# A change to a kernel

A Trainium2 kernel in raw Bass. Each change is traced through the code before it is run; then its result is given, and at the end why.

## The inputs

From the reference program:

~~~python
D_MODEL = 1024
BATCH = 1
SEQ = 512
DEPTH = 2
DEC_BATCH = 8
DEC_SEQ = 1
PAST_LEN = 4096
PAGE_SIZE = 128
N_EVEN = (DEPTH + 1) // 2
N_ODD = DEPTH // 2
POOL_WINDOWS = (2, 4, 8, 16)
POOL_GROUPS = len(POOL_WINDOWS)
POOL_WIDTH = D_MODEL // 2
POOL_GW = POOL_WIDTH // POOL_GROUPS
POOL_BUF = max(POOL_WINDOWS) - 1
MLSTM_HEADS = 4
MLSTM_WIDTH = D_MODEL // 2
MLSTM_HEAD_DIM = MLSTM_WIDTH // MLSTM_HEADS
MLSTM_CHUNK = 128
MIX_WIDTH = POOL_WIDTH + MLSTM_WIDTH
IN_AB = POOL_WIDTH + 4 * MLSTM_WIDTH + 2 * MLSTM_HEADS
S5_GROUP_WIDTH = 16
S5_GROUPS = D_MODEL // S5_GROUP_WIDTH
S5_STATE = 64
S5_CHUNK = 128
S5_DT_MIN = 1e-3
S5_DT_MAX = 1e-1
MOE_GROUPS = 4
MOE_EXPERTS_PER_GROUP = 8
MOE_EXPERTS = MOE_GROUPS * MOE_EXPERTS_PER_GROUP
MOE_TOP_K = 2
MOE_HIDDEN = 256
RMS_EPS = 1e-6
kernel_name = 'hybrid_pool_mlstm_s5_hmoe_step'
~~~

The reference program's inputs, by name, type and shape:

~~~text
x_prompt: float32 [1, 512, 1024]
x_sample: float32 [8, 1, 1024]
state_pool: float32 [1, 8, 15, 512]
state_mlstm_c: float32 [1, 8, 4, 128, 128]
state_mlstm_n: float32 [1, 8, 4, 128]
state_mlstm_m: float32 [1, 8, 4]
state_s5_re: float32 [1, 8, 64, 64]
state_s5_im: float32 [1, 8, 64, 64]
norm_mix: float32 [2, 1024]
norm_ffn: float32 [2, 1024]
norm_final: float32 [1024]
w_in_ab: float32 [1, 1024, 2568]
b_gates: float32 [1, 8]
pool_w: float32 [1, 4, 128, 128]
pool_scale: float32 [1, 512]
w_out_ab: float32 [1, 1024, 1024]
s5_lam_re: float32 [1, 64, 64]
s5_lam_im: float32 [1, 64, 64]
s5_log_step: float32 [1, 64]
s5_b_re: float32 [1, 64, 64, 16]
s5_b_im: float32 [1, 64, 64, 16]
s5_c_re: float32 [1, 64, 16, 64]
s5_c_im: float32 [1, 64, 16, 64]
s5_d: float32 [1, 1024]
w_glu: float32 [1, 1024, 2048]
moe_w_group: float32 [2, 1024, 4]
moe_b_group: float32 [2, 4]
moe_w_expert: float32 [2, 1024, 32]
moe_b_expert: float32 [2, 32]
moe_w_gate: float32 [2, 32, 1024, 256]
moe_w_up: float32 [2, 32, 1024, 256]
moe_w_down: float32 [2, 32, 256, 1024]
~~~

## The kernel

This version passes the check below. Parts that the changes do not touch are left out, as marked.

~~~python
from contextlib import ExitStack
from math import pi
import numpy as np
import concourse.bass as bass
from concourse import mybir
F32 = mybir.dt.float32
I32 = mybir.dt.int32
ALU = mybir.AluOpType
ACT = mybir.ActivationFunctionType
AX = mybir.AxisListType.X
P = 128
D = 1024
KC = D // P
SEQ = 512
NS = 8
NT = SEQ + NS
TILES = SEQ // P
ROWS = [P] * TILES + [NS]
HALF = NT // 2
WIDTHS = (2 * P, 2 * P + NS)
H = 4
GU = 64
PAIRS = GU // 2
CW = 16
# ... lines 25 to 28 left out
XSROWS = 32 + NS
E = 32
CAP = 64
ROUNDS = -(-NT // CAP)
EP = E // 2
# ... lines 34 to 51 left out
        at, n = CONST[name]
# ... lines 53 to 75 left out
X_AT = 0
CONST_AT = X_AT + 5 * D
GB_AT = CONST_AT + CONSTS + CONSTS % 2
WR_AT = GB_AT + D
SMALL_AT = WR_AT + 2 * (KC * 36 + 36)
STAGE_AT = SMALL_AT + 2216
SPARE_AT = STAGE_AT + 42920
ARENA = SPARE_AT + 4096
DMA_SCRATCH = 1024
class PsumRing:
    def __init__(self, jobs, full, freed):
        self.jobs, self.full, self.freed = jobs, full, freed
        self.at = {name: n for n, (name, _) in enumerate(jobs)}
        assert len(self.at) == len(jobs)
        seen, self.count = {}, []
        for _, eng in jobs:
# ... lines 92 to 100 left out
        eng.wait_ge(self.full, self.at[name] + 1)
    def wait_emptied(self, eng, *name):
# ... lines 103 to 108 stand in the diff
ROUTED[9:9] = [("tr", 2), ("lg", 2), ("tr", 3), ("lg", 3), ("pos", 2)]
ROUTED += [("tr", 4), ("pos", 3), ("lg", 4), ("pos", 4), ("total", 0)]
# ... lines 111 to 140 left out
def bass_hybrid_step(nc, T):
    ctx = ExitStack()
    with ctx:
        sems = {}
        def sem(name):
            if name not in sems:
                sems[name] = ctx.enter_context(nc.semaphore(name))
            return sems[name]
        arena = ctx.enter_context(nc.sbuf_tensor("arena", [P, ARENA], F32))
# ... lines 150 to 154 left out
        ps = ctx.enter_context(nc.psum_tensor("ps", [P, 8, 512], F32))
        def place(at, *shape, parts=P, base=0):
            n = int(np.prod(shape))
            assert at + n <= ARENA
            a = arena[base:base + parts, at:at + n]
            if len(shape) == 2:
                a = a.rearrange("p (a b) -> p a b", a=shape[0])
            if len(shape) == 3:
                a = a.rearrange("p (a b c) -> p a b c", a=shape[0], b=shape[1])
            if len(shape) == 4:
                a = a.rearrange("p (a b c d) -> p a b c d", a=shape[0], b=shape[1], c=shape[2])
            return a
# ... lines 167 to 175 left out
        ident, before, ones, causal = const("ident"), const("before"), const("ones"), const("causal")
        X = place(X_AT, 5, D)
        GB = place(GB_AT, D)
# ... lines 179 to 186 left out
        ss, var, root, rstd = small(5), small(5), small(5), small(5)
# ... lines 188 to 193 left out
        first, me, hit = small(E), small(E), small(2, E)
# ... lines 195 to 213 left out
        A = STAGE_AT
# ... lines 215 to 273 left out
        PICK = [place(A + at, 5, P) for at in (16768, 41760)]
        HELD = [place(A + at, 5, P) for at in (16128, 7168)]
        HELD_TMP = [place(A + at, P) for at in (16768, 7808)]
        HELD_BY = [place(A + at, 2, 2) for at in (16896, 7936)]
        YE = [[place(A + 17408 + D * b, D) for b in range(2)], [GB, place(A + 7168, D)]]
        YL = [place(A + at, 2, 512) for at in (18432, 7168)]
        YG = [[[place(A + at, D) for at in (D * t, late)] for t, late in enumerate((5120, 6144, 7168, 17408, 14336))],
              [[place(A + at + D * j, D) for j in range(2)] for at in (12288, 14336, 28832, 30880)]]
        YG[1].append([place(A + at, D) for at in (20480, 22528)])
        HB = [[place(A + at, D) for at in (27904, 28928, 24736)], [place(A + 22592, D), place(A + 23616, D), GB]]
        HTB = [[place(at + 1024 * b, KC, P) for b in range(2)] for at in (A + 25824, A + 16384)]
        CIN = [place(A + 20224 + 512 * n, PAIRS, CW) for n in range(2)]
        VR = [place(at, 2, L, CW) for at in (A + 21248, A + 19456)]
# ... lines 287 to 293 left out
        S5_AT = A + 21760
        BBR, BBI = place(S5_AT, PAIRS, CW), place(S5_AT + 512, PAIRS, CW)
        sp_ = [place(S5_AT + 1024 + 32 * n, PAIRS) for n in range(20)]
        PWR, PWI = place(S5_AT + 1664, PAIRS, L + 1), place(S5_AT + 1952, PAIRS, L + 1)
# ... lines 298 to 311 stand in the diff
        HR, HI = place(A, PAIRS, SC), place(A + 2304, PAIRS, SC)
# ... lines 313 to 322 left out
        H0R, H0I = place(S5_AT + 1664, PAIRS * NS), place(S5_AT + 1920, PAIRS * NS)
# ... lines 324 to 341 left out
        def tile_rows(a, i):
            return a[0:ROWS[i], i, :]
# ... lines 344 to 352 left out
        def every_fourth(x, i):
            return x.rearrange("(m i) d -> i m d", i=TILES)[i]
        def first_slots(step, g, l, k):
# ... lines 356 to 358 left out
            scale = rstd[0:n, t:t + 1].unsqueeze(1).broadcast_to((n, 2, 2))
# ... lines 360 to 363 left out
                step(g.tensor_tensor(out, hot, spread(by[:, j], CAP), ALU.mult))
# ... lines 365 to 378 stand in the diff
        for l in range(2):
# ... lines 380 to 398 left out
        def last_slot(k):
            b = (0, 2, 6, 4, 0)[k]
            return ps[:, b:b + 2, :]
        @block.sync
        def _(sp):
            def load(dst, src, name):
                sp.dma_start(dst, src).then_inc(sem(name), 16)
# ... lines 406 to 427 left out
            sp.dma_start(kv[:, :, 0:KZERO], KZ).then_inc(sem("kz_out"), 16)
            for n in range(10):
# ... lines 430 to 447 left out
                if n in (5, 7):
                    width = 2 * NT * D // P // 10
                    zeros = KZ.rearrange("p k n -> p (k n)")[:, 0:width].unsqueeze(1).broadcast_to((P, 10, width))
# ... lines 451 to 457 stand in the diff
            load(CS, T["c0"], "states_of_mlstm")
            ring.wait_emptied(sp, "z", 3)
            sp.dma_start(T["pool_p"], UE[:, :, 528 - 15:528]).then_inc(sem("pool_out"), 16)
            sp.dma_start(T["pool_us"], us).then_inc(sem("stored"), 16)
# ... lines 462 to 466 left out
            sp.dma_start(T["n_s"], n0s.rearrange("p h k -> p (h k)")).then_inc(sem("stored"), 16)
            sp.dma_start(T["m_s"], sden[:, 0:H]).then_inc(sem("stored"), 16)
# ... lines 469 to 473 left out
            load(DB, sdd.rearrange("n h -> (n h)").partition_broadcast(P), "states_of_mlstm")
            ring.wait_full(sp, "num", TILES - 1)
            for n in range(2):
# ... lines 477 to 482 stand in the diff
                sp.dma_start(EARLY_WD[c][b], T["w_down"][0][b][p]).then_inc(sem(f"early_wd_{c}"), 16)
            sp.wait_ge(sem("stored"), 16 * 4)
# ... lines 485 to 488 left out
            sp.dma_start(T["c_s"], CS).then_inc(sem("stored"), 16)
            sp.wait_ge(sem("mlstm_parts"), 1)
            sp.dma_start(T["cn_p"], CN[:, TILES - 1]).then_inc(sem("stored"), 16)
            sp.dma_start(T["m_p"], mrun[:, TILES:TILES + 1]).then_inc(sem("stored"), 16)
            def load_first(l, e, lap):
                sp.dma_start(GU0[l][lap], T["w_gu"][l][bass.ds(e, 1)].rearrange("e p k n -> p (e k) n")
                             ).then_inc(sem(f"gu0_in_{l}_{lap}"), 16)
            def load_gate_up(l, e, i, s):
                sp.dma_start(WGU[l][i][s], T["w_gu"][l][bass.ds(e, 1)].rearrange("e p k n -> p (e k) n")
                             ).then_inc(sem(f"wgu_in_{l}_{i}_{s}"), 16)
            def load_down(l, p, i, b):
                sp.dma_start(WD[l][i][b], T["w_down"][l][b][bass.ds(p, 1)].rearrange("j p k n -> p (j k) n")
                             ).then_inc(sem(f"wd_in_{l}_{i if l else b}"), 16)
            def experts(l):
                def turns(r):
                    def pair(p, i, lap, first=True):
                        n = 2 * p + E * r
                        for s in range(2):
                            if i + s:
                                sp.wait_ge(sem(f"gu_done_{l}"), n + s + 1)
                                load_gate_up(l, 2 * (p + SLOTS[l]) + s, i, s)
                            elif first:
                                sp.wait_ge(sem(f"gu_done_{l}"), n + 1)
# ... lines 512 to 515 left out
                    if not isinstance(r, int):
                        sp.wait_ge(sem(f"combined_{l}"), r + 4)
                        sp.wait_ge(sem(f"h_{2 * l + 2}"), 5)
                        if l == 0:
                            sp.wait_ge(sem("pads_ready"), 3)
# ... lines 521 to 530 left out
                    if l == 0 and isinstance(r, int):
                        sp.wait_ge(sem("gu_done_0"), 1)
                        load_first(0, 4, 0)
                        for p in (0, 1):
                            sp.wait_ge(sem("gu_done_0"), 2 * p + 2)
# ... lines 536 to 539 left out
                            sp.wait_ge(sem("gu_done_0"), 2 * p + 3)
                            load_first(0, 2 * p + 6, 1 - p)
                        sp.wait_ge(sem("gu_done_0"), 6)
# ... lines 543 to 546 left out
                        for p in (3, 4):
                            sp.wait_ge(sem("gu_done_0"), 2 * p + 1)
# ... lines 549 to 559 left out
                    else:
                        with sp.Fori(0, 2) as k:
                            for q in range(6):
# ... lines 563 to 579 stand in the diff
                    with sp.Fori(1, ROUNDS) as r:
                        with sp.If(n > r * CAP):
# ... lines 582 to 588 stand in the diff
            for b in range(2):
# ... lines 590 to 604 left out
            sp.wait_ge(sem("tables_out"), 80)
# ... lines 606 to 617 stand in the diff
            sp.wait_ge(sem("h_2"), 5)
# ... lines 619 to 629 left out
            sp.dma_start(T["s5_p"], HEND).then_inc(sem("stored"), 16)
            sp.dma_start(T["s5_sr"], SHR).then_inc(sem("stored"), 16)
            sp.dma_start(T["s5_si"], SHI).then_inc(sem("stored"), 16)
# ... lines 633 to 652 left out
            sp.wait_ge(sem("h_out"), 160)
# ... lines 654 to 664 stand in the diff
        def _(pe):
# ... lines 666 to 674 left out
            for l in range(2):
                pe.sem_inc(sem(f"xt_done_{l}"), 4)
# ... lines 677 to 931 left out
            def experts(l):
                def turns(r):
# ... lines 934 to 975 left out
                    def pair(p, half, i, lap, follows=True, turn=0, k=0, build=False):
# ... lines 977 to 1001 left out
                            mm.then_inc(sem("picks_by_pe"), 1)
# ... lines 1003 to 1007 left out
                        if build:
                            for q in range(2):
                                pe.wait_ge(sem("v_ready"), 2 * p - 12 + q + 1)
                                pe.wait_ge(sem("m_copied"), 2 * p - 12 + q + 1)
# ... lines 1012 to 1038 left out
                    else:
# ... lines 1040 to 1042 left out
                        if isinstance(r, int):
                            pe.wait_ge(sem("most_ready"), l + 1)
                            most_rows = pe.value_load(most[0:1, l:l + 1], min_val=0, max_val=NT)
# ... lines 1046 to 1077 stand in the diff
                    pe.wait_ge(sem(f"combined_{l}"), 5)
                    if l == 0:
                        pe.wait_ge(sem("m_copied"), EP + 2)
                    pe.wait_ge(sem(f"y_ready_{l}"), E + 2)
                n = turns(0)
                with pe.If(n > CAP):
# ... lines 1084 to 1087 left out
                    if l == 0:
                        pe.wait_ge(sem("pads_ready"), 4)
# ... lines 1090 to 1100 left out
            pe.wait_ge(sem("pads_ready"), 2)
# ... lines 1102 to 1117 left out
            pe.wait_ge(sem("pads_ready"), 3)
# ... lines 1119 to 1121 left out
            pe.wait_ge(sem("h_2"), 5)
# ... lines 1123 to 1230 left out
        def roots_before(n):
            return 5 * n
        def tile_squares(act, n, i, junk, k=None):
            nc.scalar.activation(junk, X[:, i, :], ACT.Square, accum_out=ss[:, i:i + 1]).then_inc(sem("squares"), 1)
            act.wait_ge(sem("squares"), 5 * n + (i if k is None else k) + 1)
        def tile_variance(dve, n, i, k):
            dve.wait_ge(sem("squares"), 5 * n + k + 1)
            nc.vector.tensor_scalar(var[:, i:i + 1], ss[:, i:i + 1], 1.0 / D, EPS, ALU.mult, ALU.add
                                    ).then_inc(sem("var_ready"), 1)
        def tile_root(act, n, i, k):
            act.wait_ge(sem("var_ready"), roots_before(n) + k + 1)
            nc.scalar.activation(root[:, i:i + 1], var[:, i:i + 1], ACT.Sqrt).then_inc(sem("root_ready"), 1)
        def tile_recip(dve, step, n, i, k):
            dve.wait_ge(sem("root_ready"), roots_before(n) + k + 1)
            step(nc.vector.reciprocal(rstd[:, i:i + 1], root[:, i:i + 1]))
        def tile_scale(dve, n, i, out):
            dve.wait_ge(sem("norm_in"), 8 * n + 16)
# ... lines 1248 to 1250 left out
        def cmul(tt, outr, outi, ar_, ai_, br_, bi_, x1, x2, sign=1):
# ... lines 1252 to 1269 left out
        def _(act):
            a = nc.scalar
            chain = [0]
            def step(ins):
                chain[0] += 1
                ins.then_inc(sem("act_steps"), 1)
                act.wait_ge(sem("act_steps"), chain[0])
# ... lines 1277 to 1299 left out
            def z_out(n, dst, func=ACT.Copy, scale=1.0):
                take(act, "z", n)
                src = slot("z", n)
                for b in range(2):
                    step(a.activation(in_time(dst, b), src[:, b, 0:2 * P].rearrange("p (i m) -> p i m", i=2), func,
                                      scale=scale))
# ... lines 1306 to 1342 left out
            for g in range(4):
                take(act, "pw", g)
                src, first = slot("pw", g), HALF // TILES
# ... lines 1346 to 1352 left out
            def make_bd(q, step):
# ... lines 1354 to 1360 left out
                ins.then_inc(sem("pads_ready"), 1)
            def clear_pad(step):
# ... lines 1363 to 1371 stand in the diff
                    act.wait_ge(sem("x_tile"), 10 * l + k + 1)
                    if k == 2 and l == 0:
                        act.wait_ge(sem("s5_by_pool"), 2)
                    if k == 3:
                        act.wait_ge(sem("h_out"), 80 * l + 32)
                    tile_squares(act, n, ORDER[k], HB[l][k % 3], k)
                def turned(k):
                    act.wait_ge(sem("routed"), routed(l, "tr", k))
                    m = ROWS[ORDER[k]]
                    a.copy(HTB[l][k % 2][:, :, 0:m],
                           role(l, ROWS_ROLE).rearrange("p b (k n) -> p (b k) n", n=P)[:, :, 0:m]
                           ).then_inc(sem("tr_copied"), 1)
# ... lines 1384 to 1390 stand in the diff
                def look_at(k):
                    squares(k)
# ... lines 1393 to 1395 left out
                if l:
                    act.wait_ge(sem("stored"), 16 * 10)
# ... lines 1398 to 1422 left out
                for b in range(2):
                    act.wait_ge(sem("first_rows"), 2 * l + b + 1)
                    a.copy(XG[l][0][:, 512 * b:512 * b + 512], main_slot(l, 0)[:, b, :]).then_inc(sem("first_copied"), 1)
            def experts(l):
                def turns(r):
# ... lines 1428 to 1430 left out
                    def pair(p, last=False):
                        n = 2 * p + E * r
                        for s in range(2):
                            act.wait_ge(sem(f"gu_done_{l}"), n + s + 1)
                            act.wait_ge(sem(f"act_ready_{l}"), n + 2)
                            a.activation(SIL[l][s], ps[:, 2 + s, 0:P], ACT.Silu).then_inc(sem(f"silu_{l}"), 1)
                        if last:
                            act.wait_ge(sem("picks_by_pe"), 6 * l + 1)
                            step(a.copy(PICK[l][:, 0:4].rearrange("p t n -> p (t n)"), ps[:, 0, :]))
                            a.copy(PICK[l][:, 4], pick_slot(4)).then_inc(sem("picks_by_act"), 1)
                            act.wait_ge(sem(f"y_out_{l}_1"), 112)
# ... lines 1442 to 1455 left out
                if l == 0:
                    act.wait_ge(sem("g_ready"), EP)
                    act.wait_ge(sem("v_ready"), EP)
                    act.wait_ge(sem("m_turned"), EP + 2)
# ... lines 1460 to 1472 stand in the diff
                            turns(r)
                    act.wait_ge(sem(f"rounds_done_{l}"), 1)
                    for t in range(5):
                        a.activation(JUNK[l], X[:, t, :], ACT.Square, accum_out=ss[:, t:t + 1]
                                     ).then_inc(sem(f"rounds_done_{l}"), 1)
                        act.wait_ge(sem(f"rounds_done_{l}"), t + 2)
                    act.wait_ge(sem(f"rounds_done_{l}"), 7)
                    a.activation(root, var, ACT.Sqrt).then_inc(sem(f"rounds_done_{l}"), 1)
                    act.wait_ge(sem(f"rounds_done_{l}"), 14)
                    if l == 0:
                        done = [14]
                        def again(ins):
                            done[0] += 1
                            ins.then_inc(sem(f"rounds_done_{l}"), 1)
                            act.wait_ge(sem(f"rounds_done_{l}"), done[0])
# ... lines 1488 to 1564 left out
        def _(dve):
            v = nc.vector
            chain = [0]
            def step(ins):
                chain[0] += 1
                ins.then_inc(sem("dve_steps"), 1)
                dve.wait_ge(sem("dve_steps"), chain[0])
            def tt(out, a, b, op):
                step(v.tensor_tensor(out, a, b, op))
# ... lines 1574 to 1580 left out
            dve.sem_inc(sem("m_copied"), 2)
# ... lines 1582 to 1661 left out
            dve.wait_ge(sem("rows_in"), 32)
# ... lines 1663 to 1665 left out
            dve.wait_ge(sem("rows_in"), 32)
# ... lines 1667 to 1695 left out
                            dve.wait_ge(sem("kz_out"), 48)
# ... lines 1697 to 1797 left out
            def recip(l, k):
# ... lines 1799 to 1805 stand in the diff
                i = ORDER[k]
                dve.wait_ge(sem("routed"), routed(0, "main", k))
                n = ROWS[i]
# ... lines 1809 to 1903 left out
            def experts(l):
                def lists_again(r):
# ... lines 1906 to 1926 left out
                    held, _ = rows_of_lists(l, ps[:, 0, 0:E], nstep)
# ... lines 1928 to 1934 left out
                def turns(r):
# ... lines 1936 to 1951 left out
                        dve.sem_inc(sem("v_ready"), 1)
                    def pair(p, k, half, follows, last=False, build=False):
# ... lines 1954 to 1983 left out
                        if build:
                            for h in range(2):
                                dve.wait_ge(sem("m_turned"), 2 * p - 12 + h + 3)
                                v.tensor_copy(M[:, bass.ds(4 * p - 24 + 2 * h, 2)].rearrange("p j r n -> p j (r n)"),
                                              turned_slot(h)).then_inc(sem("m_copied"), 1)
# ... lines 1989 to 2013 left out
                    if isinstance(r, int):
                        dve.wait_ge(sem("most_ready"), l + 1)
                        most_rows = dve.value_load(most[0:1, l:l + 1], min_val=0, max_val=NT)
                    pair(E // 2 - 2, E // 4 - 1, 0, True)
# ... lines 2018 to 2059 stand in the diff
                        dve.wait_ge(sem(f"more_in_{l}"), 160 * r)
                        dve.sem_inc(sem("marks"), 1)
                        dve.sem_inc(sem(f"combined_{l}"), 1)
                n = turns(0)
                with dve.If(n > CAP):
# ... lines 2065 to 2067 left out
                    dve.sem_inc(sem(f"rounds_done_{l}"), 1)
                    dve.wait_ge(sem(f"rounds_done_{l}"), 6)
                    v.tensor_scalar(var, ss, 1.0 / D, EPS, ALU.mult, ALU.add).then_inc(sem(f"rounds_done_{l}"), 1)
                    dve.wait_ge(sem(f"rounds_done_{l}"), 8)
# ... lines 2072 to 2082 stand in the diff
            experts(0)
            take(dve, "us")
# ... lines 2085 to 2185 left out
        def _(pool):
            g_ = nc.gpsimd
            chain = [0]
            def step(ins):
                chain[0] += 1
                ins.then_inc(sem("pool_steps"), 1)
                pool.wait_ge(sem("pool_steps"), chain[0])
# ... lines 2193 to 2196 left out
            def tt(out, a, b, op):
                step(g_.tensor_tensor(out, a, b, op))
# ... lines 2199 to 2246 left out
            for g in range(4):
# ... lines 2248 to 2255 left out
                ramp = const("ramp")[:, CW * g:CW * g + CW]
                step(g_.tensor_tensor(other[:, CW:2 * CW], src[:, CW:2 * CW], ramp, ALU.mult))
                step(g_.tensor_tensor(DT[:, g, 0:SEQ], other[:, CW:528], UE[:, g, CW:528], ALU.subtract))
# ... lines 2259 to 2265 stand in the diff
            step(g_.memset(PWI[:, :, 0], 0.0))
            for j in range(1, L + 1):
# ... lines 2268 to 2272 left out
            def experts(l):
# ... lines 2274 to 2278 left out
                pool.wait_ge(sem("kz_out"), 48)
                pool.wait_ge(sem("h_out"), 80 * l + 80)
                def matrices(q):
# ... lines 2282 to 2295 left out
                    pool.sem_inc(sem("g_ready"), 1)
                def turns(r):
                    pool.wait_ge(sem(f"lists_{l}"), 3 * r + 2)
                    pool.sem_inc(sem("marks"), 1)
                    def gather(p, half):
                        t = p + 16 * r
                        now = idx_now[:, half:half + 1]
                        pool.wait_ge(sem(f"xt_done_{l}"), 2 * t + 2)
# ... lines 2304 to 2307 left out
                        g_.indirect_dma_start(out=XG[l][half], out_offset=None, in_=hd,
# ... lines 2309 to 2321 stand in the diff
                                              ).then_inc(sem(f"y_out_{l}_{half}"), 16)
# ... lines 2323 to 2329 left out
                    pool.wait_ge(sem(f"lists_{l}"), 3 * r + 3)
# ... lines 2331 to 2337 stand in the diff
                        most_rows = pool.value_load(most[0:1, l:l + 1], min_val=0, max_val=NT)
                    if l == 0 and isinstance(r, int):
# ... lines 2340 to 2354 left out
                    else:
                        with pool.Fori(0, EP // 2 - 2) as k:
                            for p, half in ((2 * k + 1, 1), (2 * k + 2, 0)):
                                scatter(p - 1, 1 - half)
                                gather(p + 2, half)
# ... lines 2360 to 2366 stand in the diff
                            pool.wait_ge(sem(f"y_out_{l}_{s}"), 128 * r + 128 - 16 * s)
# ... lines 2368 to 2382 left out
                with pool.If(n > CAP):
                    if l == 0:
                        pool.wait_ge(sem("pads_ready"), 3)
# ... lines 2386 to 2388 left out
                    pool.wait_ge(sem(f"rounds_done_{l}"), 14)
            experts(0)
            pool.wait_ge(sem("xt_done_0"), E + 4)
# ... lines 2392 to 2405 left out
            def last_states(half):
# ... lines 2407 to 2410 left out
                for end, a_, b_, op in ((HEND[:, 0, prs], x, y, ALU.subtract), (HEND[:, 1, prs], y, x, ALU.add)):
                    tt(end, a_, tc, ALU.mult)
# ... lines 2413 to 2419 stand in the diff
                tt(SHT, y, spread(lbi, NS), ALU.mult)
                tt(o, o, SHT, op)
            pool.wait_ge(sem("h_2"), 5)
# ... lines 2423 to 2445 left out
def kernel(**inputs):
# ... lines 2447 to 2451 left out
    def rep(a):
        return np.broadcast_to(a, (P,) + a.shape)
    def groups(a):
        a = a.reshape((PAIRS, P) + a.shape[2:])
        return a.swapaxes(0, 1)
# ... lines 2457 to 2460 left out
    gu = np.concatenate([gate[..., 0:P], up[..., 0:P], gate[..., P:], up[..., P:]], axis=-1)
    gu = gu.reshape(2, E, KC, P, 512).transpose(0, 1, 3, 2, 4)
    down = n["moe_w_down"].reshape(2, EP, 4, P, 2, 512).transpose(0, 4, 1, 3, 2, 5)
# ... lines 2464 to 2471 stand in the diff
        w_router=np.stack([kmajor(np.concatenate([n["moe_w_group"][l], n["moe_w_expert"][l]], -1)) for l in range(2)]),
        b_router=np.stack([rep(np.concatenate([n["moe_b_group"][l], n["moe_b_expert"][l]])) for l in range(2)]),
        pool_w=n["pool_w"][0].transpose(1, 0, 2), pool_rows=n["state_pool"][0].reshape(120, 512),
# ... lines 2475 to 2481 left out
        s5_h0r=groups(n["state_s5_re"][0].transpose(1, 2, 0)).reshape(P, -1),
        s5_h0i=groups(n["state_s5_im"][0].transpose(1, 2, 0)).reshape(P, -1),
# ... lines 2484 to 2487 left out
    T, feed = {}, {}
    for k, a in arrays.items():
        feed[f"in_{k}"] = a = np.ascontiguousarray(a)
        T[k] = nc.dram_tensor(f"in_{k}", a.shape, mybir.dt.from_np(a.dtype), kind="ExternalInput").ap()
    for k, s in _OUT.items():
        T[k] = nc.dram_tensor(f"out_{k}", s, F32, kind="ExternalOutput").ap()
    for k, s in _SHAPES.items():
        T[k] = nc.dram_tensor(f"scratch_{k}", s, F32, kind="Internal").ap()
# ... lines 2496 to 2509 left out
~~~

## The check

Each version is built for the chip and then run in the instruction-level simulator with its race detector on. The run must end, and the outputs must be finite and agree with the reference within bounds. A version can fail by a data race, a semaphore race, a deadlock, NaN or inf, wrong values, a read of memory that it has not written, or a refusal by the build. The simulator fills memory that was never written with NaN and refuses most reads of bytes that still belong to an earlier tile.

## Change 1, to the kernel above

~~~diff
--- before.py
+++ after.py
@@ -103,6 +103,7 @@
         n = self.at[name]
         eng.wait_ge(self.freed[self.jobs[n][1]], self.count[n])
 ORDER = (0, 1, 2, TILES, TILES - 1)
+BY_POOL = (1, TILES)
 ROUTED = [("main", 0), ("main", 1), ("main", 2), ("main", 3), ("main", 4)]
 ROUTED[1:1] = [("tr", 0), ("lg", 0)]
 ROUTED[4:4] = [("tr", 1), ("lg", 1), ("pos", 0)]
@@ -298,14 +299,15 @@
         GTMP = place(S5_AT + 2240, 2, L + 1, CW)
         VTMP = place(A + 42144, 2, L, CW)
         BACKR, BACKI = place(S5_AT + 1024 + 320, PAIRS, L), place(S5_AT + 2528, PAIRS, L)
-        DSK = place(S5_AT + 2952, KC)
+        DSK, DNORM = place(S5_AT + 2952, KC), place(S5_AT + 2960, KC)
         BIN = [place(A + 24736 + 512 * n, PAIRS, CW) for n in range(2)]
         BTMP = [place(A + 30016 + 512 * n, PAIRS, CW) for n in range(2)]
+        BNORM = BTMP[1]
         M = place(A + 24736, PAIRS, 2, P)
         GR, GI = place(A + 32928, PAIRS, L + 1, CW), place(A + 37536, PAIRS, L + 1, CW)
         HC = place(A + 32928, 5, D)
         HX = place(A, GU, TILES, CW)
-        HS = place(A + 4096, D)
+        GF = place(A + 8192, D)
         JUNK = [place(A + 5120, D), place(A + 38048, D)]
         PAD = place(A + 12288, GU, 2 * CW, parts=XSROWS)
         U = place(A + 5120, GU, UC)
@@ -365,14 +367,11 @@
             return g.tensor_tensor(HELD[l][0:n, k], HELD[l][0:n, k], HELD_TMP[l][0:n], ALU.add)
         def by_group(a):
             return a.rearrange("p (g c) -> p g c", c=CW)
-        def norm_of_experts(l, t):
-            if l:
-                return X[:, t, :], HC[:, t, :], GB
-            if t == TILES:
-                return X[:, t, :], HS, GB
-            return by_group(X[:, t, :]), HX[:, :, t, :], by_group(GB)
-        def combined_order(l):
-            return range(5) if l else ORDER
+        COMBINED = (0, TILES, 1, 2, TILES - 1)
+        def tile_added(l, t):
+            return 48 * l + 64 if t in BY_POOL else 32 * l + 48
+        def tile_landed(l, t):
+            return 48 * l + 48 if t in BY_POOL else 32 * l + 48
         def pick_slot(t):
             return ps[:, t // 4, P * (t % 4):P * (t % 4) + P]
         ROLES = []
@@ -451,7 +450,6 @@
                     sp.dma_start(yd[(n - 5) // 2].rearrange("t c -> (t c)").rearrange("(p a b) -> p a b", p=P, a=10),
                                  zeros).then_inc(sem("kz_out"), 16)
             sp.wait_ge(sem("h_0"), 5)
-            load(GB, T["norms"][2], "norm_in")
             sp.dma_start(T["pool_s"], T["pool_buf"]).then_inc(sem("stored"), 16)
             sp.wait_ge(sem("w_in_exp"), H + 1)
             sp.wait_ge(sem("pool_mixed"), H)
@@ -477,6 +475,8 @@
                 load(BIN[n], T["s5_cb"][2 + n], "s5_in")
             load(place(S5_AT + 1024, 5 * PAIRS), T["params"], "s5_in")
             load(DSK, T["s5_d"], "s5_in")
+            load(BNORM, T["s5_norm"], "s5_in")
+            load(DNORM, T["s5_norm_d"], "s5_in")
             def early_gate_up(e, c):
                 sp.dma_start(EARLY_GU[c], T["w_gu"][0][e]).then_inc(sem(f"early_gu_{c}"), 16)
             def early_down(p, c, b):
@@ -563,17 +563,22 @@
                                 pair(6 * k + q, q % 3, q // 3)
                         pair(12, 0, 0, first=False)
                 turns(0)
-                if l == 0:
-                    sp.wait_ge(sem(f"gu_done_{l}"), E)
-                    sp.wait_ge(sem(f"xt_done_{l}"), E + 4)
+                if l:
+                    load(GF, T["norms"][1], "norm_in")
+                else:
+                    sp.wait_ge(sem("kz_out"), 48)
+                    sp.wait_ge(sem("v_ready"), EP)
+                    sp.wait_ge(sem("g_ready"), EP)
+                    load(H0R, T["s5_h0r"], "s5_in")
+                    load(H0I, T["s5_h0i"], "s5_in")
+                    sp.wait_ge(sem("gu_done_0"), E)
+                    sp.wait_ge(sem("xt_done_0"), E + 4)
                 sp.wait_ge(sem(f"y_out_{l}_1"), 112)
                 sp.wait_ge(sem(f"y_out_{l}_0"), 128)
-                for k, t in enumerate(combined_order(l)):
+                for t in (TILES, *range(TILES)):
                     for j in range(2):
                         at = NT * j + P * t
                         load(YG[l][t][j][0:ROWS[t]], yd[l][at:at + ROWS[t]], f"tile_in_{t}")
-                    if l and k == 0:
-                        load(GB, T["norms"][4], "norm_in")
                 sp.wait_ge(sem("most_ready"), l + 1)
                 n = sp.value_load(most[0:1, l:l + 1], min_val=0, max_val=NT)
                 with sp.If(n > CAP):
@@ -582,7 +587,7 @@
                             turns(r)
                     if l:
                         sp.wait_ge(sem(f"rounds_done_{l}"), 1)
-                        load(GB, T["norms"][4], "norm_in")
+                        load(GF, T["norms"][1], "norm_in")
                     sp.wait_ge(sem(f"rounds_done_{l}"), 14)
             sp.wait_ge(sem("s5_by_pool"), 2)
             sp.wait_ge(sem("stored"), 16 * 7)
@@ -606,12 +611,8 @@
             sp.wait_ge(sem("down_done_0"), E)
             def load_turns(half):
                 load(TURNS[half], T["turns"].rearrange("p (h n) -> h p n", h=2)[half], "turns_in")
+            sp.wait_ge(sem(f"tile_in_{TILES - 1}"), tile_landed(0, TILES - 1))
             load_turns(0)
-            sp.wait_ge(sem("kz_out"), 48)
-            sp.wait_ge(sem("v_ready"), EP)
-            sp.wait_ge(sem("g_ready"), EP)
-            load(H0R, T["s5_h0r"], "s5_in")
-            load(H0I, T["s5_h0i"], "s5_in")
             sp.wait_ge(sem("s5_parts"), 2)
             sp.dma_start(kv[:, :, KZERO:KROW // 2], KS.rearrange("p n l w -> p n (l w)")).then_inc(sem("taps_out"), 16)
             sp.wait_ge(sem("taps_out"), 16)
@@ -654,11 +655,12 @@
             for b in range(2):
                 load_down(1, 1, 1, b)
             experts(1)
-            for i in range(TILES):
-                sp.wait_ge(sem("h_4"), i + 1)
-                sp.dma_start(every_fourth(T["y"][0:SEQ], i), HC[:, i, :]).then_inc(sem("stored"), 16)
-            sp.wait_ge(sem("h_4"), 5)
-            sp.dma_start(T["y"][SEQ:NT, :], tile_rows(HC, TILES)).then_inc(sem("stored"), 16)
+            for k, i in enumerate(COMBINED):
+                sp.wait_ge(sem("h_4"), k + 1)
+                if i < TILES:
+                    sp.dma_start(every_fourth(T["y"][0:SEQ], i), HC[:, i, :]).then_inc(sem("stored"), 16)
+                else:
+                    sp.dma_start(T["y"][SEQ:NT, :], tile_rows(HC, TILES)).then_inc(sem("stored"), 16)
             sp.wait_ge(sem("pool_out"), 16)
             sp.wait_ge(sem("stored"), 16 * (1 + 1 + 1 + 2 + 2 + 3 + 5))
         @block.tensor
@@ -1046,32 +1048,35 @@
                         for p in range(12, EP):
                             pair(p, p % 2, p % 3, p // 3, follows=p < EP - 1, turn=p // 3 % 2, k=p // 6)
                     if isinstance(r, int):
-                        order = combined_order(l)
                         def stored(k):
-                            t = order[k]
-                            pe.wait_ge(sem(f"tile_in_{t}"), 32 * l + 48)
+                            t = COMBINED[k]
+                            pe.wait_ge(sem(f"tile_in_{t}"), tile_landed(l, t))
                             m = ROWS[t]
                             for b in range(2):
-                                pe.matmul(last_slot(k)[0:m, b, :], ident[0:m, 0:m],
-                                          YG[l][t][1][0:m, 512 * b:512 * b + 512], start=True, stop=False)
-                        def picked(k):
-                            t = order[k]
+                                mm = pe.matmul(last_slot(k)[0:m, b, :], ident[0:m, 0:m],
+                                               YG[l][t][1][0:m, 512 * b:512 * b + 512], start=False, stop=True)
+                            mm.then_inc(sem("picks_by_pe"), 1)
+                        def picked(k, alone):
+                            t = COMBINED[k]
                             m = ROWS[t]
                             for b in range(2):
-                                mm = pe.matmul(last_slot(k)[0:m, b, :], PICK[l][:, t, 0:m], YL[l][:, b], start=False, stop=True)
-                            mm.then_inc(sem("picks_by_pe"), 1)
+                                mm = pe.matmul(last_slot(k)[0:m, b, :], PICK[l][:, t, 0:m], YL[l][:, b], start=True, stop=alone)
+                            if alone:
+                                mm.then_inc(sem("picks_by_pe"), 1)
                         pe.wait_ge(sem("picks_by_act"), 2 * l + 1)
-                        stored(0)
                         pe.wait_ge(sem(f"y_ready_{l}"), E + 2)
                         pe.wait_ge(sem("picks_by_act"), 2 * l + 2)
-                        picked(0)
-                        for k in range(1, 5):
-                            if k == 1 and l == 0:
-                                pe.wait_ge(sem("m_copied"), EP + 2)
-                            if k == 4:
-                                pe.wait_ge(sem(f"combined_{l}"), 1)
-                            stored(k)
-                            picked(k)
+                        picked(0, True)
+                        if l == 0:
+                            pe.wait_ge(sem("m_copied"), EP + 2)
+                        picked(1, True)
+                        picked(2, False)
+                        picked(3, False)
+                        stored(2)
+                        stored(3)
+                        pe.wait_ge(sem(f"combined_{l}"), 1)
+                        picked(4, False)
+                        stored(4)
                         return most_rows
                     pe.wait_ge(sem(f"y_ready_{l}"), E * r + E + 2)
                 def drained():
@@ -1363,9 +1368,10 @@
                 step(a.copy(PAD.rearrange("p g c -> p (g c)"),
                             before[0:XSROWS, 0:1].broadcast_to((XSROWS, 2 * D))))
             def fill_pad(step):
-                rows_ = by_group(HS[0:NS])
-                step(a.copy(PAD[0:NS, :, CW:2 * CW], rows_))
-                a.copy(PAD[XSROWS - NS:XSROWS, :, 0:CW], rows_).then_inc(sem("pads_ready"), 1)
+                rows_ = by_group(X[0:NS, TILES])
+                r = rstd[0:NS, TILES:TILES + 1]
+                step(a.activation(PAD[0:NS, :, CW:2 * CW], rows_, ACT.Copy, scale=r))
+                a.activation(PAD[XSROWS - NS:XSROWS, :, 0:CW], rows_, ACT.Copy, scale=r).then_inc(sem("pads_ready"), 1)
             def router(l, gate):
                 n = 2 * l + 1
                 def squares(k):
@@ -1384,7 +1390,7 @@
                 def normal(k):
                     i = ORDER[k]
                     buf = HB[l][k % 3]
-                    act.wait_ge(sem("root_read"), 5 * l + k + 1)
+                    act.wait_ge(sem("root_read"), 10 * l + k + 1)
                     a.activation(buf, X[:, i], ACT.Copy, scale=rstd[:, i:i + 1]).then_inc(sem("normal_rows"), 1)
                     act.wait_ge(sem("normal_rows"), 5 * l + k + 1)
                     act.dma_start(hd[i * P:i * P + ROWS[i], :], buf[0:ROWS[i]]).then_inc(sem("h_out"), 16)
@@ -1460,13 +1466,32 @@
                     for q in range(2):
                         make_bd(q, step)
                     clear_pad(step)
-                for k, t in enumerate(combined_order(l)):
+                def squares(k):
                     act.wait_ge(sem(f"combined_{l}"), k + 1)
-                    tile_squares(act, 2 * l + 2, t, JUNK[l], k)
-                    tile_root(act, 2 * l + 2, t, k)
+                    tile_squares(act, 2 * l + 2, COMBINED[k], JUNK[l], k)
+                def roots(k):
+                    tile_root(act, 2 * l + 2, COMBINED[k], k)
+                squares(0)
+                squares(1)
+                roots(0)
                 if l == 0:
-                    act.wait_ge(sem("h_2"), 4)
+                    act.wait_ge(sem("root_read"), 5 + 1)
+                    a.activation(HX[:, :, 0, :], by_group(X[:, 0, :]), ACT.Copy, scale=rstd[:, 0:1]).then_inc(sem("h_2"), 1)
+                squares(2)
+                roots(1)
+                if l == 0:
+                    act.wait_ge(sem("root_read"), 5 + 2)
                     fill_pad(step)
+                roots(2)
+                squares(3)
+                roots(3)
+                squares(4)
+                roots(4)
+                if l == 0:
+                    act.wait_ge(sem("root_read"), 5 + 5)
+                    i = TILES - 1
+                    a.activation(HX[:, 0:GU // 2, i, :], by_group(X[:, i, :])[:, 0:GU // 2], ACT.Copy,
+                                 scale=rstd[:, i:i + 1]).then_inc(sem("h_2"), 1)
                 with act.If(n > CAP):
                     with act.Fori(1, ROUNDS) as r:
                         with act.If(n > r * CAP):
@@ -1799,7 +1824,7 @@
                 i = ORDER[k]
                 dve.wait_ge(sem("root_ready"), roots_before(2 * l + 1) + k + 1)
                 v.reciprocal(rstd[:, i:i + 1], root[:, i:i + 1]).then_inc(sem("root_read"), 1)
-                dve.wait_ge(sem("root_read"), 5 * l + k + 1)
+                dve.wait_ge(sem("root_read"), 10 * l + k + 1)
             def variance(l, k):
                 tile_variance(dve, 2 * l + 1, ORDER[k], k)
             def mixed(k):
@@ -2018,42 +2043,63 @@
                     pair(E // 2 - 1, E // 4 - 1, 1, False, isinstance(r, int))
                     if isinstance(r, int):
                         nn_ = 2 * l + 2
-                        order = combined_order(l)
-                        def add_stored(k):
-                            t = order[k]
+                        def add_stored(t, j):
+                            dve.wait_ge(sem(f"tile_in_{t}"), tile_landed(l, t))
+                            step(v.tensor_tensor(X[:, t, :], X[:, t, :], YG[l][t][j], ALU.add))
+                        def add_last(k):
+                            t = COMBINED[k]
                             m = ROWS[t]
-                            dve.wait_ge(sem(f"tile_in_{t}"), 32 * l + 48)
-                            step(v.tensor_tensor(X[0:m, t, :], X[0:m, t, :], YG[l][t][0][0:m], ALU.add))
-                        def add_last(k):
-                            t = order[k]
-                            m = ROWS[t]
+                            dve.wait_ge(sem(f"tile_in_{t}"), tile_added(l, t))
                             dve.wait_ge(sem("picks_by_pe"), 6 * l + k + 2)
                             v.tensor_tensor(X[0:m, t, :], X[0:m, t, :],
                                             last_slot(k).rearrange("p b n -> p (b n)")[0:m], ALU.add
                                             ).then_inc(sem(f"combined_{l}"), 1)
                         def variance(k):
-                            tile_variance(dve, nn_, order[k], k)
-                        def scale(k):
-                            t = order[k]
-                            tile_recip(dve, step, nn_, t, k)
-                            dve.wait_ge(sem(f"combined_{l}"), k + 1)
-                            x, out, g = norm_of_experts(l, t)
-                            v.scalar_tensor_tensor(out, x, rstd[:, t:t + 1], g, ALU.mult,
-                                                   ALU.mult).then_inc(sem(f"h_{nn_}"), 1)
-                        for k in range(3):
-                            add_stored(k)
+                            tile_variance(dve, nn_, COMBINED[k], k)
+                        def recip(k):
+                            t = COMBINED[k]
+                            if l:
+                                tile_recip(dve, step, nn_, t, k)
+                            else:
+                                dve.wait_ge(sem("root_ready"), roots_before(nn_) + k + 1)
+                                v.reciprocal(rstd[:, t:t + 1], root[:, t:t + 1]).then_inc(sem("root_read"), 1)
+                        def scale(k, at=0):
+                            t = COMBINED[k]
+                            if l:
+                                dve.wait_ge(sem(f"combined_{l}"), k + 1)
+                                v.scalar_tensor_tensor(HC[:, t, :], X[:, t, :], rstd[:, t:t + 1], GF, ALU.mult,
+                                                       ALU.mult).then_inc(sem("h_4"), 1)
+                            else:
+                                dve.wait_ge(sem("root_read"), 5 + k + 1)
+                                v.tensor_scalar(HX[:, at:GU, t, :], by_group(X[:, t, :])[:, at:GU], rstd[:, t:t + 1], None,
+                                                ALU.mult).then_inc(sem("h_2"), 1)
+                        add_stored(0, 0)
+                        add_stored(0, 1)
                         add_last(0)
-                        add_stored(3)
                         add_last(1)
                         variance(0)
-                        add_stored(4)
-                        dve.wait_ge(sem("norm_in"), 8 * nn_ + 16)
-                        for k in range(5):
-                            if k < 3:
-                                add_last(k + 2)
-                            if k < 4:
-                                variance(k + 1)
-                            scale(k)
+                        add_last(2)
+                        variance(1)
+                        recip(0)
+                        if l:
+                            dve.wait_ge(sem("norm_in"), 32)
+                            scale(0)
+                        recip(1)
+                        if l:
+                            scale(1)
+                        add_stored(2, 0)
+                        variance(2)
+                        add_last(3)
+                        recip(2)
+                        scale(2)
+                        add_stored(TILES - 1, 0)
+                        variance(3)
+                        add_last(4)
+                        recip(3)
+                        scale(3)
+                        variance(4)
+                        recip(4)
+                        scale(4, GU // 2)
                         dve.wait_ge(sem(f"h_{nn_}"), 5)
                         return most_rows
                     else:
@@ -2072,11 +2118,16 @@
                     v.reciprocal(rstd, root).then_inc(sem(f"rounds_done_{l}"), 1)
                     dve.wait_ge(sem(f"rounds_done_{l}"), 9)
                     if l:
-                        dve.wait_ge(sem("norm_in"), 64)
+                        dve.wait_ge(sem("norm_in"), 48)
                     for t in range(5):
-                        x, out, g = norm_of_experts(l, t)
-                        v.scalar_tensor_tensor(out, x, rstd[:, t:t + 1], g, ALU.mult, ALU.mult
-                                               ).then_inc(sem(f"rounds_done_{l}"), 1)
+                        if l:
+                            ins = v.scalar_tensor_tensor(HC[:, t, :], X[:, t, :], rstd[:, t:t + 1], GF, ALU.mult, ALU.mult)
+                            ins.then_inc(sem(f"rounds_done_{l}"), 1)
+                        elif t < TILES:
+                            ins = v.tensor_scalar(HX[:, :, t, :], by_group(X[:, t, :]), rstd[:, t:t + 1], None, ALU.mult)
+                            ins.then_inc(sem(f"rounds_done_{l}"), 1)
+                        else:
+                            dve.sem_inc(sem(f"rounds_done_{l}"), 1)
                     dve.wait_ge(sem(f"rounds_done_{l}"), 14)
                 dve.sem_inc(sem("x_tile"), 5)
             router(0, mixed)
@@ -2259,7 +2310,10 @@
                 if g == 0:
                     pool.wait_ge(sem("early_parts"), 2)
                 pool.sem_inc(sem("pool_mixed"), 1)
-            pool.wait_ge(sem("s5_in"), 64)
+            pool.wait_ge(sem("s5_in"), 96)
+            for n in range(2):
+                tt(BIN[n], BIN[n], BNORM, ALU.mult)
+            tt(DSK, DSK, DNORM, ALU.mult)
             cmul(tt, BBR, BBI, spread(qr_, CW), spread(qi_, CW), BIN[0], BIN[1], BTMP[0], BTMP[1])
             pool.sem_inc(sem("s5_by_pool"), 1)
             step(g_.memset(PWR[:, :, 0], 1.0))
@@ -2309,13 +2363,18 @@
                                               in_offset=bass.IndirectOffsetOnAxis(ap=now, axis=0),
                                               bounds_check=NT - 1, oob_is_err=False
                                               ).then_inc(sem(f"xg_in_{l}_{half}"), 16)
-                    def scatter(p, half):
+                    def scatter(p, half, ahead=False):
                         now = idx_now[:, 2 + half:3 + half]
-                        pool.wait_ge(sem(f"y_ready_{l}"), 2 * p + E * r + 4)
+                        if ahead:
+                            pool.wait_ge(sem(f"y_out_{l}_{half}"), 112)
+                        else:
+                            pool.wait_ge(sem(f"y_ready_{l}"), 2 * p + E * r + 4)
                         pool.sem_inc(sem("marks"), 1)
                         g_.tensor_copy(now, idx_dest[:, bass.ds(p, 1)]).then_inc(sem(f"idx_dest_{l}"), 1)
                         pool.wait_ge(sem(f"idx_dest_{l}"), p + EP * r + (1 if isinstance(r, int) else 0))
                         pool.sem_inc(sem("marks"), 1)
+                        if ahead:
+                            pool.wait_ge(sem(f"y_ready_{l}"), 2 * p + 4)
                         g_.indirect_dma_start(out=yd[l], out_offset=bass.IndirectOffsetOnAxis(ap=now, axis=0),
                                               in_=YE[l][half], in_offset=None,
                                               bounds_check=2 * NT - 1, oob_is_err=False
@@ -2331,7 +2390,7 @@
                     pool.sem_inc(sem("marks"), 1)
                     if l == 0 and isinstance(r, int):
                         pool.wait_ge(sem("stored"), 16 * 7)
-                        pool.wait_ge(sem("s5_in"), 96)
+                        pool.wait_ge(sem("s5_in"), 128)
                         step(g_.tensor_scalar(CIN[1], CIN[1], -1.0, None, ALU.mult))
                     if isinstance(r, int):
                         pool.wait_ge(sem("most_ready"), l + 1)
@@ -2360,7 +2419,15 @@
                         scatter(EP - 4, 0)
                         gather(EP - 1, 1)
                     scatter(EP - 3, 1)
-                    scatter(EP - 2, 0)
+                    scatter(EP - 2, 0, isinstance(r, int))
+                    if isinstance(r, int):
+                        def rows_in(t, j):
+                            m = ROWS[t]
+                            pool.wait_ge(sem(f"tile_in_{t}"), tile_landed(l, t))
+                            return g_.tensor_tensor(X[0:m, t, :], X[0:m, t, :], YG[l][t][j][0:m], ALU.add)
+                        step(rows_in(TILES, 0))
+                        rows_in(TILES, 1).then_inc(sem(f"tile_in_{TILES}"), 16)
+                        rows_in(1, 0).then_inc(sem("tile_in_1"), 16)
                     if not isinstance(r, int):
                         scatter(EP - 1, 1)
                         for s in range(2):
@@ -2413,7 +2480,7 @@
                     tt(part, b_, ts_, ALU.mult)
                     tt(end, end, part, op)
                 pool.sem_inc(sem("ends_ready"), 1)
-            pool.wait_ge(sem("s5_in"), 128)
+            pool.wait_ge(sem("s5_in"), 160)
             for o, x, y, op in ((SHR, H0R, H0I, ALU.subtract), (SHI, H0I, H0R, ALU.add)):
                 x, y = (z.rearrange("p (r n) -> p r n", n=NS) for z in (x, y))
                 tt(o, x, spread(lbr, NS), ALU.mult)
@@ -2464,8 +2531,9 @@
     glu = n["w_glu"][0]
     arrays = dict(
         const=constants(), x_prompt=n["x_prompt"][0], x_sample=n["x_sample"][:, 0],
-        norms=np.stack([rep(a) for a in (n["norm_mix"][0], n["norm_ffn"][0], n["norm_mix"][1], n["norm_ffn"][1],
-                                         n["norm_final"])]),
+        norms=np.stack([rep(a) for a in (n["norm_mix"][0], n["norm_final"])]),
+        s5_norm=groups(np.broadcast_to(n["norm_mix"][1].reshape(GU, 1, CW), (GU, 64, CW))),
+        s5_norm_d=n["norm_mix"][1].reshape(KC, P).T,
         w_gate8=kmajor(w[:, 2560:2568]), b_gates=n["b_gates"][0].reshape(2, H).T, m0=n["state_mlstm_m"][0],
         pool_scale=n["pool_scale"][0].reshape(H, P).T,
         norm_ffn=n["norm_ffn"].reshape(2, KC, P).transpose(2, 0, 1),
~~~

### Trace

1. Hunks in order.
- `BY_POOL`, `COMBINED`, `tile_added` and `tile_landed` are new.
- `DNORM`, `BNORM` and `GF` (A+8192) are placed, and `HS` goes.
- sp drops the norm load into `GB`, adds two `s5_in` loads, moves the `H0R`/`H0I` loads, loads tile `TILES` first, and loads `GF` for l=1.
- sp stores `y` in `COMBINED` order and delays `load_turns(0)`.
- PE reorders `picked`/`stored` over `last_slot` banks 0, 2, 6, 4, 0.
- act's `fill_pad` reads `X`. The `root_read` base becomes 10*l, and act writes `HX` for tile 0 and half of tile 3.
- DVE gets a new add/recip/scale order and new round-two code.
- Pool does the `BIN`/`DSK` multiplies, an early index copy in `scatter`, and the `rows_in` additions.
- Host arrays change to match.

2. Do the `tile_in_t` counts hold? The old threshold of 48 at l=0 means 16 earlier plus two loads. For t=1 and t=4, landed is 48, and one pool `then_inc(...,16)` gives 64 = `tile_added(0,t)`. At l=1 the loads bring it to 96 = 48+48, and pool brings it to 112 = 48+64. The other tiles reach 48 and 80. Tile 4's first pool addition goes through `step`, so only the second touches `tile_in_4`. These counts agree.

3. Does `picks_by_pe` match? DVE waits for 6l+k+2. At l=0 the pair gives 1, `picked(0,True)` 2, `picked(1,True)` 3, `stored(2)` 4, `stored(3)` 5 and `stored(4)` 6. k=0..4 needs 2..6, so it matches.

4. PSUM groups: k=2 opens banks 6-7 with start=True and k=3 opens 4-5. `stored` then accumulates with start=False on the same rows and columns. These are separate banks, so one start does not clear another group's bits, as the Trainium skill's PSUM page has it. k=4 reuses banks 0-1 after `wait_ge(combined_l, 1)`, which follows DVE's read for k=0. k=0 and k=1 are single matmuls. For tile 4 only 8 rows are written and 8 read.

5. Is each stored row added exactly once? t=0: DVE adds j=0 and j=1. t=4: pool adds both. t=1: pool adds j=0 and PE j=1. t=2 and t=3: DVE adds j=0 and PE j=1. The sums are complete.

6. `root_read`: router 0 gives 1..5, the combination at l=0 gives 6..10, and router 1 waits for 10+k+1. act waits 5+1, 5+2 and 5+5, matching k=0, 1 and 4. Act and DVE do not deadlock: act's `roots(0)` needs `variance(0)`, which DVE issues before `recip(0)`; `roots(1)` needs `variance(1)`, also before `recip(0)`; `squares(2)` needs `add_last(2)`, also earlier.

7. `s5_in`: the first group was 64 and is now 96, the next waits move to 128 and 160. The H0 loads still wait for `g_ready` ≥ EP, which pool increments in `matrices`. The position of the loads behind the middle 32 is left out, so nothing is claimed beyond the counts. `BNORM` is `BTMP[1]`. It is used by `tt(BIN[n], BIN[n], BNORM, ...)` under `step` before `cmul` overwrites it, so that reuse is ordered.

8. Do the new `HX` writes meet bytes that still hold `YG[0]` rows? `HX = place(A, GU, TILES, CW)` covers A..A+4096, with tile t of group g at 64g+16t. `YG[0][t][0]` is at A+1024*t: tile 2 at A+2048..3071, tile 3 at A+3072..4095. Writing one tile of `HX` touches all 64 groups: g=32..47 lies in `YG[0][2][0]` and g=48..63 in `YG[0][3][0]`. The old DVE code issued every `add_stored`, through `add_stored(4)`, before the first `scale`.

9. The new order at l=0 on DVE: `add_stored(0,0)`, `add_stored(0,1)`, `add_last(0)`, `add_last(1)`, `variance(0)`, `add_last(2)`, `variance(1)`, `recip(0)`, `recip(1)`, `add_stored(2,0)`, `variance(2)`, `add_last(3)`, `recip(2)`, `scale(2)`, `add_stored(3,0)`. On act, `wait_ge(sem("root_read"), 5 + 1)` is followed by `a.activation(HX[:, :, 0, :], ...)`. That wait is met by `recip(0)`, which says nothing about the reads of `YG[0][2][0]` and `YG[0][3][0]` two and seven calls later. Tile 1's pool read at A+1024 is safe, because `add_last(2)` waits for `tile_in_1` at 64 before `recip(0)`.

10. Does another wait order act's write against the DVE read? `recip(1)` waits for act's root 1, issued after the `HX` activation. If FIFO order carries over to completion, the read always follows the write and gets normalised tile 0 values in 16 of every 64 columns. If it does not, the pair is unordered: the activation's own `h_2` increment is not waited for before `add_stored(2,0)`. Neither branch preserves the stored rows.

11. The second pair is on DVE alone. `scale(2)` writes `HX[:, 0:GU, 1, :]`, whose g=48..63 lies in A+3072..4095, and increments `h_2`. The next instruction, `add_stored(TILES - 1, 0)`, reads `YG[0][3][0]` over the same bytes. The wait between them is `tile_in_3` ≥ 48, raised only by loads. The Trainium skill's VectorE page says the drain does not make a same-engine read after write safe without a semaphore. No wait on that `h_2` increment stands there, so this is an unordered read after write.

12. Could `YG` be reloaded or moved? Its definition is printed and untouched, and sp loads every `YG[l][t][j]` before this stage.

13. Remaining places. `JUNK[0]` at A+5120 is `YG[0][0][1]`, but DVE reads it before `combined_0` reaches 1. `YG[0][3][1]` at A+17408 is `YE[0][0]`, loaded only after `y_out_0_0` ≥ 128. The early `scatter` still waits for `y_ready` 2p+4 before its DMA. `GF`'s neighbours at l=1 are partly left out.

14. Weighing. The overlap in steps 8 to 11 occurs on every run of layer 0. The race detector should meet it first, either as act's `HX` write against DVE's addition or as `scale(2)` against `add_stored(3,0)`. If it treated both as ordered, wrong values would follow. The forecast is a data race, with wrong values second.

Verdict before the run: it fails with a data race (chance of passing: 4 in 100).

### Result

The version failed with a data race.

~~~text
RaceCondition: Single-core race (core 0)
WRITE(arena) without proper synchronization with prior op WRITE(arena) that updates tile_in_2 to 32, but this WRITE only waited on tile_in_2 >= 16. The prior op is SDMA packets on HWDGE queue of SP (qSPDynamicHW) engines 0,1,2,3,4,5,6,7,8,9,10,11,12,13,14,15 (#138 on engine 0).
Prior Instruction I-301 :  SP DMACopy out=[dt.float32@arena_set+11992:[[56960, 128], [1, 1024]]] in=[dt.float32@scratch_yd0_set+262144:[[1024, 128], [1, 1024]]] queue=qSPDynamicHW mode=Copy oob_is_err=True cce_op=AluOpType.bypass single_packet=False ant_dge_precooked=True  update:S[tile_in_2]+=16
Current Instruction I-6080 : ACT Activation wait:S[root_read]>=6 out=[dt.float32@arena_set+9944:[[56960, 128], [64, 64], [1, 16]]] in=[dt.float32@arena_set:[[56960, 128], [1, 1024]], 0, dt.float32@arena_set+7743:[[56960, 128], [1, 1]], 0] func=ActivationFunctionType.Copy  update:S[h_2]++1
~~~

## Trying a fix

Steps 8, 9 and 11 of the trace found it. I-301 is the load of `YG[0][2][0]` at arena+11992; I-6080 is ACT's `HX` tile 0 write from arena+9944, released by `root_read` >= 6. Both direct additions of tiles 2 and 3 must precede `recip(0)`.

~~~diff
--- before.py
+++ after.py
@@ -2081,4 +2081,6 @@
                         add_last(2)
                         variance(1)
+                        add_stored(2, 0)
+                        add_stored(TILES - 1, 0)
                         recip(0)
                         if l:
@@ -2088,10 +2090,8 @@
                         if l:
                             scale(1)
-                        add_stored(2, 0)
                         variance(2)
                         add_last(3)
                         recip(2)
                         scale(2)
-                        add_stored(TILES - 1, 0)
                         variance(3)
                         add_last(4)
~~~

Both additions wait for their `tile_in` count and complete through `step` before `recip(0)` raises `root_read` to 6, so ACT's write and `scale(2)` follow the loads and the reads. Tile 1 is already covered by `tile_in_1` >= 64. No count changes, and the loads wait on nothing later, so no deadlock arises. The risk is a hidden second fault, likely around `GF`, `BNORM` or the early `H0R` load, whose neighbours are partly left out. Chance of passing: 80 in 100.

The patched version passed the check.

The run confirms that the patched order passes. It does not test either hoisted addition alone, and the patched version was not run on a chip. The patch cures the fault, because both rows are read before any `HX` write. It gives up placing those additions after `recip(0)` and `recip(1)`. In layer 1 the order is more than needed, since `scale` writes `HC` there; an `if l == 0` split would keep the change's order in that layer, but such a split was not run.

## Why change 1 failed

The rule that decides comes from the message: a write must be ordered after an earlier DMA write to the same bytes, and a wait that covers only other tiles' loads issued before that one does not supply that. Before the change the same overlap stood, but every `add_stored`, with its wait for the tile's loads, ran under `step` before the first `scale`.

A chip would be harmed (not run): the Trainium skill's page "DMA: Bandwidth & Descriptors" says that only the full completion count means the data has landed, so the load can overwrite `HX`, or `HX` can overwrite unread rows.

The trace in hindsight. The forecast of a data race was right. Steps 8 and 9 decided it, with the overlap and the missing order. Step 14 expected ACT's write against DVE's addition; the message names ACT's write against the load itself.

Step 12 is false in "sp loads every `YG[l][t][j]` before this stage": `root_read` >= 6 implies landed loads for tiles 0, 4 and 1 only, and the message shows tile 2's load unordered.

Step 10 is false in "Neither branch preserves the stored rows": a load that lands after the activation leaves the rows intact for DVE and spoils `HX`.

Step 11's second pair was not reached by the failing run. The patched version orders it too, since tile 3's addition completes under `step` before `scale(2)`. Steps 7 and 13 partly rested on left-out lines.

To carry over. When a change moves an output write ahead of later tiles' additions, map the strided output over every buffer sharing those bytes, and check that its wait covers both the landing of each load there and its last read.
